# A change to a kernel

A Trainium2 kernel in Tile. Each change is traced through the code before it is run; then its result is given, and at the end why.

## The inputs

From the reference program:

~~~python
D_MODEL = 1024
BATCH = 1
SEQ = 512
DEPTH = 1
D_MIX = D_MODEL
D_LRU = D_MIX // 2
D_ATTN = D_MIX - D_LRU
LRU_BLOCKS = 8
LRU_BLOCK_W = D_LRU // LRU_BLOCKS
CONV_W = 4
LRU_C = 8.0
N_HEADS = 8
HEAD_DIM = D_ATTN // N_HEADS
MOBA_BLOCK = 256
MOBA_TOPK = 3
Q_CHUNK = 16
EPS = 1e-6
D_IN = 2 * D_LRU + 4 * D_ATTN
kernel_name = "hymba_rglru_moba_adaln_layer"
_drawn_inputs = setup_inputs
def setup_inputs(seed: int = 0) -> dict:
    key = jax.random.key(seed)
    ks = jax.random.split(key, 16)
    f32 = jnp.float32
    x = jax.random.normal(ks[0], (BATCH, SEQ, D_MODEL), f32)
    c = jax.random.normal(ks[1], (BATCH, D_MODEL), f32)
    w_ada = jax.random.normal(ks[2], (DEPTH, D_MODEL, 3 * D_MODEL), f32) * D_MODEL ** -0.5
    b_ada = jax.random.normal(ks[3], (DEPTH, 3 * D_MODEL), f32) * 0.01
    norm_g = 1.0 + 0.02 * jax.random.normal(ks[4], (DEPTH, D_MODEL), f32)
    w_in = jax.random.normal(ks[5], (DEPTH, D_MODEL, D_IN), f32) * D_MODEL ** -0.5
    conv_w = jax.random.normal(ks[6], (DEPTH, CONV_W, D_LRU), f32) * CONV_W ** -0.5
    conv_b = jax.random.normal(ks[7], (DEPTH, D_LRU), f32) * 0.01
    lru_wa = jax.random.normal(ks[8], (DEPTH, LRU_BLOCKS, LRU_BLOCK_W, LRU_BLOCK_W), f32) * LRU_BLOCK_W ** -0.5
    lru_ba = jax.random.normal(ks[9], (DEPTH, D_LRU), f32) * 0.01
    lru_wi = jax.random.normal(ks[10], (DEPTH, LRU_BLOCKS, LRU_BLOCK_W, LRU_BLOCK_W), f32) * LRU_BLOCK_W ** -0.5
    lru_bi = jax.random.normal(ks[11], (DEPTH, D_LRU), f32) * 0.01
    a0 = jax.random.uniform(ks[12], (DEPTH, D_LRU), f32, minval=0.9, maxval=0.999)
    lru_lambda = jnp.log(a0) - jnp.log1p(-a0)
    q_norm_g = 1.0 + 0.02 * jax.random.normal(ks[13], (DEPTH, HEAD_DIM), f32)
    k_norm_g = 1.0 + 0.02 * jax.random.normal(ks[14], (DEPTH, HEAD_DIM), f32)
    w_out = jax.random.normal(ks[15], (DEPTH, D_MIX, D_MODEL), f32) * D_MIX ** -0.5
    return {"x": x, "c": c, "w_ada": w_ada, "b_ada": b_ada, "norm_g": norm_g, "w_in": w_in,
            "conv_w": conv_w, "conv_b": conv_b, "lru_wa": lru_wa, "lru_ba": lru_ba,
            "lru_wi": lru_wi, "lru_bi": lru_bi, "lru_lambda": lru_lambda,
            "q_norm_g": q_norm_g, "k_norm_g": k_norm_g, "w_out": w_out}
def setup_inputs(seed=0):
    import zlib
    import numpy as np
    out = dict(_drawn_inputs(seed))
    spreads = {}
    factors = {'b_ada': 4.207,
     'norm_g': 5.327,
     'conv_b': 19.75,
     'lru_ba': 64.0,
     'lru_bi': 60.21,
     'q_norm_g': 8.0,
     'k_norm_g': 8.0}
    for name, (base, spread) in spreads.items():
        noise = np.random.default_rng([zlib.crc32(name.encode()), seed]).standard_normal(out[name].shape)
        drawn = base * np.exp(spread * noise) if base else spread * noise
        out[name] = __import__('jax').numpy.asarray(drawn.astype(out[name].dtype))
    for name, factor in factors.items():
        out[name] = (out[name] * factor).astype(out[name].dtype)
    return out
~~~

## The kernel

This version passes the check below.

~~~python
from collections import deque
from contextlib import ExitStack
import concourse.bass as bass
import concourse.tile as tile
from concourse import mybir
from concourse.masks import make_identity
from concourse._compat import with_exitstack
F32 = mybir.dt.float32
F32R = mybir.dt.float32r
BF16 = mybir.dt.bfloat16
AF = mybir.ActivationFunctionType
ALU = mybir.AluOpType
AX = mybir.AxisListType
MULT, ADD, SUB, MAX = ALU.mult, ALU.add, ALU.subtract, ALU.max
P = 128
S = 512
D = 1024
KT = D // P
NT = S // P
NH = 8
EPS = 1e-6
NEG = -3.0e38
C_C, C_BSH, C_BSC, C_NG, C_CW, C_CB, C_BA, C_LAM, C_GQ, C_GK = 0, 8, 16, 24, 32, 48, 52, 60, 64, 65
NCOL = 66
NSLOT = 71
RESERVE = 10
SAME, SWITCH = 0.13, 0.1
EPS_PICK, ALPHA = 0.2, 0.1
NSTAGE = 3
NC1 = 896
T0, TK, LEAD, NWARM, WSTEP = 15.5, 5.2, 4.0, 18, 0.35
class Buf:
    def __init__(self, name, kind, dt=F32, n=512, bank=None, t=None):
        self.name, self.kind, self.dt, self.n, self.bank, self.t = name, kind, dt, n, bank, t
        self.ops, self.state, self.prev, self.left, self.unit = [], {}, None, 0, None
    def f(self):
        return self.t.bitcast(F32)
class Op:
    def __init__(self, i, fn, costs, out_lat):
        self.i, self.fn, self.costs, self.out_lat = i, fn, costs, out_lat
        self.preds, self.succs, self.bufs = set(), [], []
        self.dl, self.start, self.fin, self.eng = None, None, None, None
class Plan:
    LAT = {"PE": 0.25, "ACT": 0.22, "DVE": 0.2, "POOL": 0.22, "DMA": 2.1}
    def __init__(self, pe_t0, window, dma_window, bias):
        self.bias = bias
        self.ops, self.pe_t, self.banks, self.wides = [], pe_t0, {}, {}
        self.window, self.dma_window = window, dma_window
    def slot(self, name, dt=F32, n=512):
        return Buf(name, "slot", dt, n)
    def bank(self, name, i):
        b = Buf(name, "bank", bank=i)
        b.prev = self.banks.get(i)
        self.banks[i] = b
        return b
    def wide(self, name, i, shape, dt=F32):
        b = Buf(name, "wide", dt, shape)
        b.unit, b.prev = i, self.wides.get(i)
        self.wides[i] = b
        return b
    def op(self, fn, costs, reads=(), writes=(), out_lat=None, dl=None, rel=0.0, window=None, sbuf=None, bulk=False, bias=None, mode="full"):
        o = Op(len(self.ops), fn, costs, out_lat)
        o.mode = mode
        o.bulk, o.bias = bulk, self.bias if bias is None else bias
        o.est, o.sbuf, o.free = rel, True, window
        for lst, wr in ((reads, False), (writes, True)):
            for x in lst:
                b, key = x if isinstance(x, tuple) else (x, None)
                if b.prev is not None and not b.ops:
                    o.preds.update(b.prev.ops)
                for k2, (ws, rs) in b.state.items():
                    if key is None or k2 is None or key == k2:
                        o.preds.update(ws)
                        if wr:
                            o.preds.update(rs)
                if wr:
                    if key is None:
                        b.state = {}
                    b.state[key] = ([o], [])
                else:
                    b.state.setdefault(key, ([], []))[1].append(o)
                if not b.ops or b.ops[-1] is not o:
                    b.ops.append(o)
                o.bufs.append(b)
                if b.kind == "bank":
                    o.sbuf = False
        if sbuf is not None:
            o.sbuf = sbuf
        o.preds.discard(o)
        for p in o.preds:
            p.succs.append(o)
        o.own = "PE" in costs and dl is None
        if "PE" in costs:
            o.dl = o.want = self.pe_t
            self.pe_t += costs["PE"]
        if dl is not None:
            o.dl = dl
        self.ops.append(o)
        return o
    @staticmethod
    def locks(o, e):
        return e == "POOL" or (e == "DVE" and o.sbuf)
    def schedule(self):
        for o in reversed(self.ops):
            c = min(o.costs.values())
            lat = max(self.LAT[e] for e in o.costs)
            best = [s.dl - (0 if "PE" in o.costs and "PE" in s.costs else lat) - c for s in o.succs]
            if o.dl is not None:
                best.append(o.dl)
            o.dl = min(best)
        for o in self.ops:
            seen = []
            for b in o.bufs:
                if b not in seen:
                    seen.append(b)
                    b.left += 1
            o.bufs = seen
            o.np = len(o.preds)
        free = {"slot": [(0.0, i) for i in range(NSLOT)], "stage": [(0.0, i) for i in range(NSTAGE)]}
        eng = {"PE": 0.0, "ACT": 0.0, "DVE": 0.0, "POOL": 0.0, "DMA": 1.0}
        ready = [o for o in self.ops if o.np == 0]
        order, port, late, mode = [], 0.0, 0.0, "full"
        while ready:
            best = None
            for o in ready:
                st = o.est
                ok = True
                need = {}
                for b in o.bufs:
                    if b.kind in free and b.unit is None:
                        need[b.kind] = need.get(b.kind, 0) + 1
                if (need and "PE" not in o.costs) or "DMA" in o.costs:
                    wide = o.free if o.free is not None else self.dma_window if "DMA" in o.costs else self.window
                    st = max(st, o.dl + late - wide)
                for kind, n in need.items():
                    if kind == "slot" and o.bulk and len(free[kind]) < n + RESERVE:
                        ok = False
                        break
                    if len(free[kind]) < n:
                        ok = False
                        break
                    st = max(st, sorted(free[kind])[n - 1][0])
                if not ok:
                    continue
                e, s = min(((e, max(st, eng[e], port if self.locks(o, e) else 0.0)) for e in o.costs),
                           key=lambda es: es[1] + o.costs[es[0]] + o.bias.get(es[0], 0.0))
                if e == "PE" and o.mode != mode:
                    s += SWITCH
                o.cand = (e, s)
                if best is None or s < best[0]:
                    best = (s, o)
            if best is None:
                raise RuntimeError("no buffer left: " + str([[b.name for b in o.bufs] for o in ready][:5]))
            s0, o0 = best
            e0 = o0.cand[0]
            o = min((r for r in ready if getattr(r, "cand", None) and r.cand[0] == e0 and r.cand[1] <= s0 + EPS_PICK),
                    key=lambda r: r.cand[1] + ALPHA * r.dl)
            for r in ready:
                if r is not o:
                    r.cand = None
            e, s = o.cand
            o.eng, o.start, o.fin = e, s, s + o.costs[e]
            eng[e] = o.fin
            if self.locks(o, e):
                port = o.fin
            if e == "PE":
                mode = o.mode
            if e == "PE" and o.own:
                late = max(0.0, s - o.want)
            for b in o.bufs:
                if b.kind in free and b.unit is None:
                    free[b.kind].sort()
                    b.unit = free[b.kind].pop(0)[1]
            for b in o.bufs:
                b.left -= 1
                if b.left == 0 and b.kind in free:
                    free[b.kind].append((max(x.fin for x in b.ops) + 0.1, b.unit))
            ready.remove(o)
            order.append(o)
            for q in o.succs:
                q.np -= 1
                q.est = max(q.est, o.fin + (0 if e == "PE" and "PE" in q.costs else SAME if e in q.costs
                                            else self.LAT[e] + (0.08 if "PE" in q.costs else 0.0)))
                if q.np == 0:
                    ready.append(q)
        order.sort(key=lambda o: (o.start, o.i))
        return order
def c_act(n, ap=0, ps=False):
    return (0.052 if ps else 0.095) + n / 1200 + 0.093 * ap
def c_dve(n, ap=0, ps=False, fast=False):
    return 0.07 + (n / 2 if fast else n) / 960 + 0.065 * ap
def c_tt(n):
    return {"DVE": c_dve(n), "POOL": 0.13 + 0.00225 * n}
def c_mm(n, k=1):
    return k * (0.0133 + n / 2400)
@with_exitstack
def hybrid_layer_kernel(ctx: ExitStack, tc, x, small, bgate, wbd, wad, w1, wp, out):
    nc = tc.nc
    act, dve, pool, pe, sp = nc.scalar, nc.vector, nc.gpsimd, nc.tensor, nc.sync
    ctx.enter_context(tc.manual_schedule())
    cp = ctx.enter_context(tc.tile_pool(name="cp", bufs=1))
    ps = ctx.enter_context(tc.tile_pool(name="ps", bufs=1, space=bass.MemoryType.PSUM))
    pl = Plan(13.0, 26.0, 40.0, {"DVE": 0.5})
    op, slot, bank, wide = pl.op, pl.slot, pl.bank, pl.wide
    def fixed(name, shape, dt=F32):
        return Buf(name, "fixed", t=cp.tile(shape, dt, name=name))
    def copy(dst, d_ap, src, s_ap, n, psum=False, scale=None, reads=(), bulk=False, bias=None):
        ap = 0 if scale is None else 1
        def fn(e):
            if e is act:
                act.activation(d_ap(), s_ap(), AF.Copy, scale=1.0 if scale is None else scale())
            elif scale is None:
                dve.tensor_copy(d_ap(), s_ap())
            else:
                dve.tensor_scalar(d_ap(), s_ap(), scale(), None, op0=MULT)
        return op(fn, {"ACT": c_act(n, ap, psum), "DVE": c_dve(n, ap, psum, not psum)}, [src, *reads], [dst],
                  bulk=bulk, bias=bias)
    def tt(dst, d_ap, a, a_ap, b, b_ap, n, alu, psum=False, dve_only=False):
        def fn(e):
            e.tensor_tensor(d_ap(), a_ap(), b_ap(), op=alu)
        costs = {"DVE": c_dve(n)} if psum or dve_only else c_tt(n)
        return op(fn, costs, [a, b], [dst])
    def split(src, s_ap, n, name, bulk=False, dve_only=False):
        h, l = slot(name + "h", F32R, n), slot(name + "l", F32R, n)
        copy(h, lambda: h.t[:, :n], src, s_ap, n, bulk=bulk)
        tt(l, lambda: l.t[:, :n], src, s_ap, h, lambda: h.f()[:, :n], n, SUB,
           dve_only=dve_only)
        return h, l
    def dma(fn, mb, writes, extra=0.0, **kw):
        ndma[0] += 1
        if ndma[0] < 45 and "dl" not in kw:
            kw["dl"] = 0.001 * ndma[0]
        return op(lambda e: fn(), {"DMA": 0.05 + mb * 2.55 + extra}, [], writes, out_lat=2.0, **kw)
    ndma = [0]
    sm = fixed("sm", [P, NCOL])
    dma(lambda: sp.dma_start(sm.t, small), 0.06, [sm])
    xw = [wide(f"x{i}", i, (2, D)) for i in range(2)]
    for t in range(NT):
        dma(lambda t=t: sp.dma_start(xw[t // 2].t[:, t % 2, :], x[t * P:(t + 1) * P, :]), 0.5, [(xw[t // 2], t)],
            1.0 if t == 2 else 0.1)
    ident, ones = fixed("ident", [P, P]), fixed("ones", [P, P])
    maskf = fixed("maskf", [P, 512])
    warm, nhalf = fixed("warm", [P, 128], BF16), fixed("nhalf", [P, 8])
    op(lambda e: make_identity(nc, ident.t), {"POOL": 0.6}, [], [ident])
    op(lambda e: dve.memset(ones.t, 1.0), {"DVE": 0.1}, [], [ones])
    onesr = fixed("onesr", [P, P], F32R)
    op(lambda e: dve.tensor_copy(onesr.t, ones.t), {"DVE": 0.15}, [ones], [onesr])
    op(lambda e: dve.memset(warm.t, 0.0), {"DVE": 0.1}, [], [warm])
    op(lambda e: dve.memset(nhalf.t, -0.5), {"DVE": 0.1}, [], [nhalf])
    def mk_mask(e):
        pool.memset(maskf.t, 0.0)
        pool.affine_select(maskf.t[:, 384:], maskf.t[:, 384:], pattern=[[-1, P]], compare_op=ALU.is_ge, fill=NEG,
                           base=0, channel_multiplier=1)
    op(mk_mask, {"POOL": 0.8}, [], [maskf])
    def col(base, i=0, n=1):
        return sm.t[:, base + i:base + i + n]
    cs, hb, gqk = fixed("cs", [P, 8]), fixed("hb", [P, 8]), fixed("gqk", [P, 1])
    gm, ga_ = fixed("gm", [P, 8, 2]), fixed("gad", [P, 8, 2])
    op(lambda e: act.activation(cs.t, col(C_C, 0, 8), AF.Tanh, scale=0.5), {"ACT": 0.2}, [sm], [cs])
    def mk_cs(e):
        dve.scalar_tensor_tensor(cs.t, cs.t, 1.0, col(C_C, 0, 8), op0=ADD, op1=MULT)
        dve.tensor_scalar(cs.t, cs.t, 0.5, None, op0=MULT)
    op(mk_cs, {"DVE": 0.2}, [sm], [cs])
    csz = fixed("csz", [P, 8, 32])
    op(lambda e: pool.memset(csz.t, 0.0), {"POOL": 0.3}, [], [csz])
    op(lambda e: dve.tensor_copy(csz.t[:, :, 0:1], cs.t.unsqueeze(2)), {"DVE": 0.1}, [cs], [csz], sbuf=False)
    def mk_gm(e):
        dve.memset(gm.t[:, :, 0:1], 1.0)
        dve.tensor_copy(gm.t[:, :, 1:2], col(C_NG, 0, 8).unsqueeze(2))
        dve.tensor_copy(ga_.t[:, :, 0:1], col(C_BSH, 0, 8).unsqueeze(2))
        dve.scalar_tensor_tensor(ga_.t[:, :, 1:2], col(C_BSC, 0, 8).unsqueeze(2), 1.0, gm.t[:, :, 1:2], op0=ADD,
                                 op1=MULT)
    op(mk_gm, {"DVE": 0.4}, [sm], [gm, ga_], sbuf=False)
    op(lambda e: dve.tensor_scalar(hb.t, col(C_BA, 0, 8), 0.5, None, op0=MULT), {"DVE": 0.1}, [sm], [hb], sbuf=False)
    op(lambda e: dve.scalar_tensor_tensor(gqk.t, col(C_GQ), 0.125, col(C_GK), op0=MULT, op1=MULT),
       {"DVE": 0.1}, [sm], [gqk], sbuf=False)
    nl, ex, den, z, z2, po = (fixed(n_, [P, 4]) for n_ in ("nl", "ex", "den", "zz", "z2", "po"))
    sp4, sn4 = fixed("sp4", [P, 4]), fixed("sn4", [P, 4])
    lam = col(C_LAM, 0, 4)
    def sp_a(e):
        dve.tensor_scalar(nl.t, lam, -1.0, None, op0=MULT)
        dve.tensor_tensor(ex.t, lam, nl.t, op=MAX)
    op(sp_a, {"DVE": 0.2}, [sm], [nl, ex], sbuf=False)
    op(lambda e: act.activation(ex.t, ex.t, AF.Exp, scale=-1.0), {"ACT": 0.2}, [], [ex])
    def tiny(fn, reads, writes, n=1, rel=0.0):
        op(lambda e: fn(), {"DVE": 0.13 * n}, reads, writes, sbuf=False, rel=rel)
    tiny(lambda: dve.tensor_scalar(den.t, ex.t, 2.0, None, op0=ADD), [ex], [den])
    tiny(lambda: dve.reciprocal(den.t, den.t), [], [den])
    tiny(lambda: dve.tensor_tensor(z.t, ex.t, den.t, op=MULT), [ex, den], [z])
    tiny(lambda: dve.tensor_tensor(z2.t, z.t, z.t, op=MULT), [z], [z2])
    tiny(lambda: dve.tensor_scalar(po.t, z2.t, 2.0 / 17.0, None, op0=MULT), [z2], [po])
    for d in (15, 13, 11, 9, 7, 5, 3):
        tiny(lambda d=d: dve.scalar_tensor_tensor(po.t, po.t, 2.0 / d, z2.t, op0=ADD, op1=MULT), [z2], [po])
    tiny(lambda: dve.scalar_tensor_tensor(po.t, po.t, 2.0, z.t, op0=ADD, op1=MULT), [z], [po])
    tiny(lambda: dve.tensor_scalar(nl.t, nl.t, 0.0, None, op0=MAX), [], [nl])
    tiny(lambda: dve.tensor_tensor(sp4.t, po.t, nl.t, op=ADD), [po, nl], [sp4])
    tiny(lambda: dve.tensor_scalar(sn4.t, sp4.t, -4.0, None, op0=MULT), [sp4], [sn4])
    tiny(lambda: dve.tensor_scalar(sp4.t, sp4.t, 4.0, None, op0=MULT), [], [sp4])
    xs = [wide(f"xs{i}", 2 + i, (4, S)) for i in range(2)]
    x_ring = deque([0, 1, 2, 6, 7])
    EDL = 9.0
    for t in range(NT):
        w = xw[t // 2]
        ss, r, nh = fixed(f"ss{t}", [P, 2]), fixed(f"r{t}", [P, 1]), 1 if t < 2 else 2
        for i in range(nh):
            def sq(e, t=t, w=w, ss=ss, i=i, n=D // nh):
                junk = xs[1].t.rearrange("p k s -> p (k s)")[:, (t % 2) * D + i * n:(t % 2) * D + (i + 1) * n]
                src = w.t[:, t % 2, i * n:(i + 1) * n]
                if e is act:
                    act.activation(junk, src, AF.Square, accum_out=ss.t[:, i:i + 1])
                else:
                    dve.scalar_tensor_tensor(junk, src, 1.0, src, op0=MULT, op1=MULT, accum_out=ss.t[:, i:i + 1])
            op(sq, {"ACT": c_act(D // nh, 1) + 0.1 * nh, "DVE": c_dve(D // nh) + 0.15}, [(w, t)],
               [(xs[1], ("j", t % 2, i)), (ss, i)], bias={})
        def ms(e, ss=ss, r=r, nh=nh):
            if nh == 2:
                dve.tensor_tensor(r.t, ss.t[:, 0:1], ss.t[:, 1:2], op=ADD)
            dve.tensor_scalar(r.t, r.t if nh == 2 else ss.t[:, 0:1], 1.0 / D, EPS, op0=MULT, op1=ADD)
        op(ms, {"DVE": 0.1 * nh}, [ss], [r], sbuf=False)
        op(lambda e, r=r: pool.tensor_tensor(r.t, r.t, nhalf.t[:, 0:1], op=ALU.pow), {"POOL": 0.5}, [nhalf], [r])
        def xr_(e, t=t, w=w, r=r):
            v = w.t[:, t % 2, :]
            dve.tensor_scalar(v, v, r.t, None, op0=MULT)
        op(xr_, {"DVE": c_dve(D, 1, fast=True)}, [r], [(w, t)])
    def x_tr(t, i):
        x_ring.rotate(-1)
        b, w = bank(f"xT{t}{i}", x_ring[-1]), xw[t // 2]
        def fn(e):
            for k in range(4):
                c0 = (4 * i + k) * P
                pe.transpose(b.t[:, k * P:(k + 1) * P], w.t[:, t % 2, c0:c0 + P], ident.t)
        op(fn, {"PE": 0.45}, [(w, t), ident], [b], dl=EDL + t + 7.0 * i)
        src = lambda: b.t.rearrange("p (k s) -> p k s", k=4)
        dst = lambda: xs[i].t[:, :, t * P:(t + 1) * P]
        copy((xs[i], t), dst, b, src, 512, psum=True, reads=[(xs[i], ("j", u, h)) for u in (0, 1) for h in (0, 1)] if i else [],
             bias={})
    NA, NB = 512, NC1 - 512
    warm_ps2 = bank("warm2", 5)
    T_ = [T0 + TK * i for i in range(KT)]
    GROUPS, PEADA = ((0,), (1,), (2,), (3, 4), (5, 6), (7,)), (4, 1, 0)
    for i in range(NWARM):
        op(lambda e: [pe.matmul(warm_ps2.t[:, :P], warm.t, warm.t, start=True, stop=True) for _ in range(4)],
           {"PE": 0.4}, [warm], [warm_ps2], dl=40.0, rel=1.0 + WSTEP * i)
    pl.pe_t = 11.0
    misc = bank("misc", 3)
    acc1 = []
    gs = fixed("gs", [P, 8, 2])
    hh, hl, ada, W1 = [None] * KT, [None] * KT, {}, {}
    def load_ada(i):
        ks = GROUPS[i]
        n = len(ks)
        nd = KT // n
        acc = slot(f"ada{i}", n=256 * n)
        part = bank(f"adap{i}", PEADA[i]) if i < len(PEADA) else None
        for r in range(n):
            st = Buf(f"st{i}{r}", "stage")
            for q in range(2):
                dma(lambda st=st, q=q, r=r: sp.dma_start(st.t[:, q * 1024:(q + 1) * 1024],
                                                         wad[ks[0] + r, :, q * 1024:(q + 1) * 1024]), 0.5, [(st, q)],
                    (0.1, 0.3, 0.1)[i] if i < 3 else 0.0)
            if part is not None:
                for q in range(2):
                    def mm(e, q=q, st=st):
                        for j in range(4):
                            d = 4 * q + j
                            pe.matmul(part.t[32 * j:32 * j + 32, :256], csz.t[:, d, :],
                                      st.t[:, d * 256:(d + 1) * 256], start=q == 0, stop=q == 1,
                                      tile_position=(0, 32 * j))
                    op(mm, {"PE": 0.55}, [(st, q), csz], [part], dl=T_[ks[0]] - 5 + q, mode="col32")
                op(lambda e: act.activation(acc.t[:, :256], part.t[:, :256], AF.Copy), {"ACT": c_act(256, 0, True)},
                   [part], [acc], dl=T_[ks[0]] - 3.5)
                continue
            for j in range(nd):
                def stt(e, st=st, j=j, d=nd * r + j):
                    w, c_ = st.t[:, j * 256 * n:(j + 1) * 256 * n], cs.t[:, d:d + 1]
                    if d == 0:
                        dve.tensor_scalar(acc.t[:, :256 * n], w, c_, None, op0=MULT)
                    else:
                        dve.scalar_tensor_tensor(acc.t[:, :256 * n], w, c_, acc.t[:, :256 * n], op0=MULT, op1=ADD)
                op(stt, {"DVE": c_dve(256 * n, 1, fast=r + j == 0)}, [(st, j * 2 // nd), cs], [acc])
        for q, k in enumerate(ks):
            ada[k] = (acc, 256 * q)
    def load_w(k):
        a, b = slot(f"wa{k}"), slot(f"wb{k}", n=NB)
        dma(lambda: sp.dma_start(a.t, w1[k, :, :512]), 0.25, [a])
        dma(lambda: sp.dma_start(b.t[:, :NB], w1[k, :, 512:]), 0.25 * NB / 512, [b])
        W1[k] = (split(a, lambda: a.t, 512, f"wA{k}", dve_only=k < 2),
                 split(b, lambda: b.t[:, :NB], NB, f"wB{k}", dve_only=k < 2))
    def gs_make(k, n):
        def mm(e):
            for k2 in range(k, k + n):
                acc, c0 = ada[k2]
                for o in (0, 1):
                    pe.matmul(misc.t[:, 2 * k2 + o:2 * k2 + o + 1], acc.t[:, c0 + o * P:c0 + (o + 1) * P],
                              ones.t[:, 0:1], start=True, stop=True)
        op(mm, {"PE": 0.43 * n}, [ada[k][0], ones], [(misc, k)], dl=T_[k] - LEAD)
        g = gs.t[:, k:k + n, :]
        def mk(e):
            m = misc.t[:, 2 * k:2 * (k + n)].rearrange("p (k o) -> p k o", o=2)
            dve.tensor_tensor(g, m, gm.t[:, k:k + n, :], op=MULT)
            dve.tensor_tensor(g, g, ga_.t[:, k:k + n, :], op=ADD)
        op(mk, {"DVE": 0.25}, [(misc, k), gm, ga_], [(gs, k)], sbuf=False)
    def h_make(k):
        src = lambda: xs[k // 4].t[:, k % 4, :]
        key = next(ks[0] for ks in GROUPS if k in ks)
        sh, g = gs.t[:, k, 0:1], gs.t[:, k, 1:2]
        hf = slot(f"hf{k}")
        xkeys = [(xs[k // 4], t) for t in range(NT)]
        def mk_h(dst, e):
            if e is act:
                act.activation(dst.t, src(), AF.Identity, bias=sh, scale=g)
            else:
                dve.tensor_scalar(dst.t, src(), g, sh, op0=MULT, op1=ADD)
        op(lambda e: mk_h(hf, e), {"ACT": c_act(512, 2)}, [*xkeys, (gs, key)], [hf])
        hh[k], hl[k] = slot(f"h{k}h", F32R), slot(f"h{k}l", F32R)
        if k < 2:
            op(lambda e: mk_h(hh[k], e), {"DVE": c_dve(512, 2, fast=True)}, [*xkeys, (gs, key)], [hh[k]])
        else:
            op(lambda e: act.activation(hh[k].t, hf.t, AF.Copy) if e is act else dve.tensor_copy(hh[k].t, hf.t),
               {"ACT": c_act(512), "DVE": c_dve(512, fast=True)}, [hf], [hh[k]])
        tt(hl[k], lambda: hl[k].t, hf, lambda: hf.t, hh[k], lambda: hh[k].f(), 512, SUB, dve_only=k < 2)
    def mm1(k, j, terms):
        g, c0 = (0, j * P) if j < 4 else (1, (j - 4) * P)
        acc, (wh, wl) = acc1[j], W1[k][g]
        todo = [((wh, hh[k]), (wl, hh[k]), (wh, hl[k]))[i] for i in terms]
        def fn(e):
            for i, (a, b) in zip(terms, todo):
                pe.matmul(acc.t, a.t[:, c0:c0 + P], b.t, start=k == 0 and i == 0, stop=k == KT - 1 and i == 2)
        op(fn, {"PE": c_mm(512, len(terms))}, [*{t for ab in todo for t in ab}], [acc])
    load_ada(0)
    load_w(0)
    for t in range(NT):
        for i in range(2):
            x_tr(t, i)
    load_ada(1)
    gs_make(0, 1)
    h_make(0)
    load_w(1)
    load_ada(2)
    acc1 += [bank(f"xl{j}", 4 + j) for j in range(4)] + [bank(f"gl{j}", j) for j in range(NC1 // P - 4)]
    gs_make(1, 1)
    h_make(1)
    load_w(2)
    load_ada(3)
    for k in range(KT):
        pl.pe_t = T_[k]
        if k + 3 < KT:
            load_w(k + 3)
        if k in (1, 3):
            load_ada((k + 7) // 2)
        nj = len(acc1)
        for i, (j, terms) in enumerate([(j, (0, 1)) for j in range(nj)] + [(j, (2,)) for j in range(nj)]):
            mm1(k, j, terms)
            if i == 1 and k + 2 < KT:
                ks = next(g for g in GROUPS if k + 2 in g)
                if k + 2 == ks[0]:
                    gs_make(k + 2, len(ks))
                h_make(k + 2)
    xl_ps, gl_ps = acc1[:4], acc1[4:]
    def w_piece(i, n=4):
        st = Buf(f"wp{i}", "stage")
        dma(lambda: sp.dma_start(st.t[:, :n * 512], wp[i, :, :n * 512]), 0.25 * n, [st])
        return [split(st, lambda j=j: st.t[:, j * 512:(j + 1) * 512], 512, f"w{i}_{j}", True) for j in range(n)]
    gacc, gbc = [], []
    GW = 60.0
    def gate_acc():
        for hf in range(2):
            g = slot(f"ga{hf}")
            op(lambda e, g=g: pool.memset(g.t, 0.0), {"POOL": 0.5}, [], [g], window=GW)
            dma(lambda g=g, hf=hf: sp.dma_start(g.t[0:1, :], bgate[:, hf * 512:(hf + 1) * 512]), 0.01, [g], window=GW)
            gacc.append(g)
        for i in range(4):
            st = Buf(f"wg{i}", "stage")
            dma(lambda st=st, i=i: sp.dma_start(st.t, wp[4 + i]), 1.0, [st], window=GW)
            for dd in range(2):
                for hf in range(2):
                    def stt(e, st=st, dd=dd, hf=hf, d=2 * i + dd):
                        w = st.t[:, dd * 1024 + hf * 512:dd * 1024 + (hf + 1) * 512]
                        dve.scalar_tensor_tensor(gacc[hf].t, w, cs.t[:, d:d + 1], gacc[hf].t, op0=MULT, op1=ADD)
                    op(stt, {"DVE": c_dve(512, 1)}, [st, cs], [gacc[hf]])
    def gate_bc(b_):
        for hf in range(2):
            b = bank(f"gb{hf}", b_[hf])
            g_h, g_l = split(gacc[hf], lambda hf=hf: gacc[hf].t, 512, f"gas{hf}")
            def mm(e, b=b, g_h=g_h, g_l=g_l):
                pe.matmul(b.t, onesr.t, g_h.t, start=True, stop=False)
                pe.matmul(b.t, onesr.t, g_l.t, start=False, stop=True)
            op(mm, {"PE": c_mm(512, 2)}, [onesr, g_h, g_l], [b])
            g = slot(f"gbc{hf}")
            copy(g, lambda g=g: g.t, b, lambda b=b: b.t, 512, psum=True)
            gbc.append(g)
    def z_half(accs, wk, natural, first, hooks=()):
        for a, acc in enumerate(accs):
            for j in range(4):
                kt = (0 if first else 4) + j
                wh, wl = wk[j]
                def fn(e, a=a, acc=acc, j=j, kt=kt, wh=wh, wl=wl):
                    for p, (hx, wx) in enumerate(((hh, wh), (hl, wh), (hh, wl))):
                        s0, s1 = first and j == 0 and p == 0, (not first) and j == 3 and p == 2
                        if natural:
                            pe.matmul(acc.t, hx[kt].t[:, a * P:(a + 1) * P], wx.t, start=s0, stop=s1)
                        else:
                            pe.matmul(acc.t, wx.t[:, a * P:(a + 1) * P], hx[kt].t, start=s0, stop=s1)
                op(fn, {"PE": c_mm(512, 3)}, [hh[kt], hl[kt], wh, wl], [acc])
            if a < len(hooks) and hooks[a] is not None:
                hooks[a]()
    wb_ = slot("wbd")
    dma(lambda: sp.dma_start(wb_.t, wbd), 0.25, [wb_], dl=35.0)
    wbh, wbl = split(wb_, lambda: wb_.t, 512, "wbd")
    xc, gg, ti, aa_, wv, yl = ([None] * 4 for _ in range(6))
    def conv(j):
        c = xc[j] = slot(f"xc{j}")
        op(lambda e: act.activation(c.t, xl_ps[j].t, AF.Identity, bias=col(C_CB, j), scale=col(C_CW, 12 + j)),
           {"ACT": c_act(512, 2, True)}, [xl_ps[j], sm], [c])
        for lag in (1, 2, 3):
            op(lambda e, lag=lag: dve.scalar_tensor_tensor(
                c.t[:, lag:], xl_ps[j].t[:, :S - lag], col(C_CW, 4 * (3 - lag) + j), c.t[:, lag:], op0=MULT, op1=ADD),
               {"DVE": c_dve(512, 1, True)}, [xl_ps[j], sm], [c])
    def silu2(src, name):
        g = slot(name)
        op(lambda e: act.activation(g.t, src.t, AF.Tanh, scale=0.5), {"ACT": c_act(512, 0, True)}, [src], [g])
        op(lambda e: dve.scalar_tensor_tensor(g.t, g.t, 1.0, src.t, op0=ADD, op1=MULT), {"DVE": c_dve(512, 0, True)},
           [src], [g])
        return g
    def gates(j, b_):
        pb = [bank(f"pr{j}{i}", b_[i]) for i in range(2)]
        xs_h, xs_l = split(xc[j], lambda: xc[j].t, 512, f"xcs{j}")
        def mm(e):
            for i, (w, v_) in enumerate(((wbh, xs_h), (wbl, xs_h), (wbh, xs_l))):
                for q in range(2):
                    r = slice(64 * q, 64 * q + 64)
                    pe.matmul(pb[q].t, w.t[r, j * P:(j + 1) * P], v_.t[r, :], start=i == 0, stop=i == 2)
        op(mm, {"PE": c_mm(512, 3)}, [wbh, wbl, xs_h, xs_l], pb, mode="row")
        tr, t_ = slot(f"tr{j}"), slot(f"t_{j}")
        ti[j], aa_[j], wv[j] = slot(f"ti{j}"), slot(f"aa{j}"), slot(f"wv{j}")
        for i, dst in enumerate((tr, ti[j])):
            for q in range(2):
                def th(e, i=i, q=q, dst=dst):
                    r = slice(64 * i, 64 * i + 64)
                    act.activation(dst.t[64 * q:64 * q + 64, :], pb[q].t[r, :], AF.Tanh,
                                   bias=hb.t[r, 2 * j + q:2 * j + q + 1], scale=0.5)
                op(th, {"ACT": c_act(512, 1, True)}, [(pb[q], i), hb], [(dst, q)])
        op(lambda e: act.activation(aa_[j].t, tr.t, AF.Exp, bias=sn4.t[:, j:j + 1], scale=sn4.t[:, j:j + 1]),
           {"ACT": c_act(512, 2)}, [tr, sn4], [aa_[j]])
        op(lambda e: act.activation(t_.t, tr.t, AF.Tanh, bias=sp4.t[:, j:j + 1], scale=sp4.t[:, j:j + 1]),
           {"ACT": c_act(512, 2)}, [tr, sp4], [t_])
        tt(wv[j], lambda: wv[j].t, aa_[j], lambda: aa_[j].t, aa_[j], lambda: aa_[j].t, 512, MULT)
        def w_(e):
            dve.scalar_tensor_tensor(wv[j].t, wv[j].t, 1.0, t_.t, op0=ADD, op1=MULT)
            dve.memset(wv[j].t[:, 0:1], 1.0)
        op(w_, {"DVE": c_dve(512) + 0.07}, [t_], [wv[j]])
        op(lambda e: dve.scalar_tensor_tensor(ti[j].t, ti[j].t, 1.0, xc[j].t, op0=ADD, op1=MULT),
           {"DVE": c_dve(512)}, [xc[j]], [ti[j]])
    def lru_sqrt():
        def fn(e):
            for j in range(4):
                act.activation(wv[j].t, wv[j].t, AF.Sqrt, scale=1.0 / 16.0)
        op(fn, {"ACT": 4 * c_act(512) + 2.6}, [], [*wv])
    def lru_scan(j):
        w, c = wv[j], xc[j]
        tt(w, lambda: w.t, w, lambda: w.t, ti[j], lambda: ti[j].t, 512, MULT)
        op(lambda e: dve.tensor_tensor_scan(c.t, aa_[j].t, w.t, 0.0, op0=MULT, op1=ADD), {"DVE": 1.13},
           [aa_[j], w], [c])
    def lru_out(j):
        c = xc[j]
        tt(c, lambda: c.t, c, lambda: c.t, gg[j], lambda: gg[j].t, 512, MULT)
        yl[j] = split(c, lambda: c.t, 512, f"yl{j}")
    qTh, qTl, kTh, kTl = (wide(n_, i, (4, S), F32R) for i, n_ in enumerate(("qTh", "qTl", "kTh", "kTl")))
    qn = {}
    def qk_norm(src, key):
        sq = slot(f"n{key[0]}{key[1]}")
        m = fixed(f"ms{key[0]}{key[1]}", [P, 8])
        def r3(a):
            return a.rearrange("p (h d) -> p h d", h=NH)
        op(lambda e: act.activation(sq.t, src.t, AF.Square), {"ACT": c_act(512, 0, True)}, [src], [sq])
        def red(e):
            dve.tensor_reduce(m.t, r3(sq.t), axis=AX.X, op=ADD)
            dve.tensor_scalar(m.t, m.t, 1.0 / 64.0, EPS, op0=MULT, op1=ADD)
        op(red, {"DVE": 0.8}, [sq], [m], sbuf=False)
        op(lambda e: pool.tensor_tensor(m.t, m.t, nhalf.t, op=ALU.pow), {"POOL": 1.65}, [nhalf], [m])
        op(lambda e: dve.tensor_tensor(r3(sq.t), r3(src.t), m.t.unsqueeze(2).to_broadcast([P, NH, 64]), op=MULT),
           {"DVE": c_dve(512, 0, True)}, [src, m], [sq])
        qn[key] = sq
    def qk_tr(key, b_):
        which, t = key
        b = bank(f"T{which}{t}", b_)
        s_ = qn.pop(key)
        def fn(e):
            for hp in range(4):
                pe.transpose(b.t[:, hp * P:(hp + 1) * P], s_.t[:, hp * P:(hp + 1) * P], ident.t)
        op(fn, {"PE": 0.44}, [s_, ident], [b])
        th, tl = (kTh, kTl) if which == "k" else (qTh, qTl)
        def src():
            return b.t.rearrange("p (h s) -> p h s", h=4)
        def dst(x_):
            return x_[:, :, t * P:(t + 1) * P]
        sc = (lambda: gqk.t) if which == "k" else None
        copy((th, t), lambda: dst(th.t), b, src, 512, psum=True, scale=sc, reads=[gqk])
        op(lambda e: dve.scalar_tensor_tensor(dst(tl.t), src(), gqk.t if which == "k" else 1.0, dst(th.f()),
                                              op0=MULT, op1=SUB), {"DVE": c_dve(512, 1, True)},
           [b, (th, t), gqk], [(tl, t)])
    vt, gga, ya, Pb, Tb, pv, yy, wo = [], [None] * 4, {}, {}, {}, {}, {}, []
    t_ring, u_ring = deque([1, 2]), deque([0])
    def take(ring):
        ring.rotate(-1)
        return ring[-1]
    def st_qk(a, hp):
        for t in (a + 1, a):
            n = (t + 1) * P
            bb = [bank(f"S{t}{hp}{e_}", 4 + 2 * (t - a) + e_) for e_ in range(2)]
            def fn(e, t=t, n=n, bb=bb):
                for i, (x_, y_) in enumerate(((qTh, kTh), (qTh, kTl), (qTl, kTh))):
                    for e_ in range(2):
                        r = slice(64 * e_, 64 * e_ + 64)
                        pe.matmul(bb[e_].t[:, :n], x_.t[r, hp, t * P:(t + 1) * P], y_.t[r, hp, 0:n], start=i == 0,
                                  stop=i == 2)
            op(fn, {"PE": c_mm(n, 3)}, [(qTh, t), (qTl, t)]
               + [(x_, i) for x_ in (kTh, kTl) for i in range(t + 1)], bb, mode="row")
            for e_ in range(2):
                softmax(t, hp, e_, n, bb[e_])
    def softmax(t, hp, e_, n, b):
        st = fixed(f"st{t}{hp}{e_}", [P, 3])
        p_ = slot(f"P{t}{hp}{e_}")
        op(lambda e: dve.tensor_tensor_reduce(p_.t[:, :n], b.t[:, :n], maskf.t[:, 512 - n:], -1.0, -NEG, op0=ADD,
                                              op1=ALU.min, accum_out=st.t[:, 0:1]),
           {"DVE": c_dve(n) + 0.08}, [b, maskf], [p_, (st, 0)])
        op(lambda e: act.activation(p_.t[:, :n], p_.t[:, :n], AF.Exp, bias=st.t[:, 0:1], scale=-1.0,
                                    accum_out=st.t[:, 1:2]),
           {"ACT": c_act(n, 2)}, [(st, 0)], [p_, (st, 1)])
        op(lambda e: dve.reciprocal(st.t[:, 2:3], st.t[:, 1:2]), {"DVE": 0.08}, [(st, 1)], [(st, 2)], sbuf=False)
        def scl(e):
            if e is act:
                act.activation(p_.t[:, :n], p_.t[:, :n], AF.Copy, scale=st.t[:, 2:3])
                return
            e.tensor_scalar(p_.t[:, :n], p_.t[:, :n], st.t[:, 2:3], 1.0, op0=MULT, op1=MULT)
        op(scl, {"POOL": 0.24 + n / 1200, "DVE": c_dve(n, 1, fast=True), "ACT": c_act(n, 1)}, [(st, 2)], [p_])
        Pb[t, hp, e_] = p_
    def st_tr(a, hp):
        for e_ in range(2):
            lo, hi = Pb.pop((a, hp, e_)), Pb.pop((a + 1, hp, e_))
            for c in range((a + 2) // 2):
                b, pt = bank(f"PT{a}{hp}{e_}{c}", take(t_ring)), slot(f"pt{a}{hp}{e_}{c}")
                todo = [(256 * (kb % 2) + 128 * i, kb, p_) for kb in (2 * c, 2 * c + 1)
                        for i, p_ in enumerate((lo, hi)) if kb <= a]
                if 2 * c + 1 > a:
                    todo.append((256, a + 1, hi))
                def fn(e, b=b, todo=todo):
                    for o_, kb, p_ in todo:
                        pe.transpose(b.t[:, o_:o_ + P], p_.t[:, kb * P:(kb + 1) * P], ident.t)
                op(fn, {"PE": 0.109 * len(todo)}, [lo, hi, ident], [b])
                n = 128 * len(todo)
                copy(pt, lambda pt=pt, n=n: pt.t[:, :n], b, lambda b=b, n=n: b.t[:, :n], n, psum=True)
                Tb.setdefault((a, hp), {})[e_, c] = pt
    def st_pv(a, hp):
        if hp % 2 == 0:
            pv[a] = bank(f"pv{a}{hp}", 3)
            yy[a] = slot(f"y{a}{hp}")
        pt, b, y_, h0 = Tb.pop((a, hp)), pv[a], yy[a], 256 * (hp % 2)
        def fn(e):
            for kb in range(a + 2):
                n, o_ = (256, 0) if kb <= a else (128, 128)
                for e_ in range(2):
                    hd = 2 * hp + e_
                    pe.matmul(b.t[64 * e_:64 * e_ + 64, h0 + o_:h0 + o_ + n], vt[kb].t[:, hd * 64:(hd + 1) * 64],
                              pt[e_, kb // 2].t[:, 256 * (kb % 2):256 * (kb % 2) + n], start=kb == 0, stop=kb == a + 1)
        op(fn, {"PE": 0.26 + 0.435 * (a + 1)}, [*pt.values(), *vt[:a + 2]], [(b, hp)], mode="col")
        op(lambda e: dve.scalar_tensor_tensor(y_.t[:, h0:h0 + 256], b.t[:, h0:h0 + 256], 0.5,
                                              gga[hp].t[:, a * P:(a + 2) * P], op0=MULT, op1=MULT),
           {"DVE": c_dve(256)}, [(b, hp), gga[hp]], [(y_, hp)])
        if hp % 2 == 1:
            ya[a, hp // 2] = split(y_, lambda: y_.t, 512, f"ya{a}{hp}")
    def unit(t, dh, c=0, cn=512, last=False):
        b = bank(f"u{t}{dh}{c}", take(u_ring))
        a = t - t % 2
        for kt in range(KT):
            wh, wl = wo[dh][kt]
            if kt < 4:
                (yh, yl_), c0 = yl[kt], t * P
            else:
                (yh, yl_), c0 = ya[a, (kt - 4) // 2], 256 * (kt % 2) + (t - a) * P
            def fn(e, wh=wh, wl=wl, yh=yh, yl_=yl_, c0=c0, kt=kt):
                for i, (y_, w) in enumerate(((yh, wh), (yl_, wh), (yh, wl))):
                    pe.matmul(b.t[:, :cn], y_.t[:, c0:c0 + P], w.t[:, c:c + cn], start=kt == 0 and i == 0,
                              stop=kt == KT - 1 and i == 2)
            op(fn, {"PE": c_mm(cn, 3)}, [wh, wl, yh, yl_], [b])
        tmp = slot(f"o{t}{dh}{c}")
        o = dh * 512 + c
        tt(tmp, lambda: tmp.t[:, :cn], b, lambda: b.t[:, :cn], gbc[dh], lambda: gbc[dh].t[:, c:c + cn], cn, MULT,
           psum=True)
        xr = slot(f"xr{t}{dh}{c}")
        dma(lambda: sp.dma_start(xr.t[:, :cn], x[t * P:(t + 1) * P, o:o + cn]), 0.25 * cn / 512, [xr], window=12.0)
        tt(tmp, lambda: tmp.t[:, :cn], xr, lambda: xr.t[:, :cn], tmp, lambda: tmp.t[:, :cn], cn, ADD, dve_only=last)
        op(lambda e: sp.dma_start(out[t * P:(t + 1) * P, o:o + cn], tmp.t[:, :cn]), {"DMA": 0.7 * cn / 512}, [tmp], [],
           out_lat=2.0, dl=pl.pe_t + 3.0)
    def g_tile(w4, name):
        b = bank(name, take(u_ring))
        for kt in range(KT):
            wh, wl = w4[kt // 4]
            def fn(e, kt=kt, wh=wh, wl=wl):
                c0 = (kt % 4) * P
                for p, (hx, wx) in enumerate(((hh, wh), (hl, wh), (hh, wl))):
                    pe.matmul(b.t, wx.t[:, c0:c0 + P], hx[kt].t, start=kt == 0 and p == 0,
                              stop=kt == KT - 1 and p == 2)
            op(fn, {"PE": c_mm(512, 3)}, [hh[kt], hl[kt], wh, wl], [b])
        return silu2(b, name)
    for j in range(4):
        conv(j)
    for j in range(3):
        gg[j] = silu2(gl_ps[j], f"gg{j}")
    zb = [3, 0, 1, 2]
    kb_ = [bank(f"k{t}", zb[t]) for t in range(4)]
    z_half(kb_, w_piece(0), True, True, [None, None, None, lambda: (gates(0, (4, 5)), gates(1, (6, 7)))])
    z_half(kb_, w_piece(1), True, False, [None, None, lambda: (gates(2, (4, 5)), gates(3, (6, 7)))])
    for t in range(4):
        qk_norm(kb_[t], ("k", t))
    qb_ = [bank(f"q{t}", zb[t]) for t in range(4)]
    z_half(qb_, w_piece(2), True, True, [None] + [lambda t=t: qk_tr(("k", t), 4 + t) for t in range(3)])
    lru_sqrt()
    z_half(qb_, w_piece(3), True, False, [lambda: qk_tr(("k", 3), 7)])
    for t in range(4):
        qk_norm(qb_[t], ("q", t))
    for j in range(4):
        lru_scan(j)
    vb = [bank(f"v{t}", zb[t]) for t in range(4)]
    z_half(vb, w_piece(8), True, True, [None] + [lambda t=t: qk_tr(("q", 3 - t), 4 + t) for t in range(3)])
    z_half(vb, w_piece(9), True, False, [lambda: qk_tr(("q", 0), 7)])
    for t in range(4):
        v_ = slot(f"vt{t}")
        copy(v_, lambda v_=v_: v_.t, vb[t], lambda t=t: vb[t].t, 512, psum=True)
        vt.append(v_)
    gate_acc()
    filler = deque()
    def gate_tiles(i, names):
        def first(i=i):
            wk = w_piece(i, 2 * len(names))
            for h_, (lst, j) in enumerate(names):
                filler.append(lambda h_=h_, lst=lst, j=j, wk=wk: lst.__setitem__(
                    j, g_tile(wk[2 * h_:2 * h_ + 2], f"g{i}{h_}")))
        return first
    groups = [gate_tiles(10, ((gga, 0), (gga, 1))), gate_tiles(11, ((gga, 2), (gga, 3))),
              gate_tiles(12, ((gg, 3),))]
    def fill():
        if not filler and groups:
            groups.pop(0)()
        if filler:
            filler.popleft()()
    items = [(a, hp) for a in (2, 0) for hp in range(4)]
    st_qk(*items[0])
    fill()
    for i in range(len(items)):
        if i + 1 < len(items):
            st_qk(*items[i + 1])
        fill()
        if i < 3:
            fill()
        if i == 2:
            gate_bc((3, 3))
            for j in range(4):
                lru_out(j)
            for dh in range(2):
                wo.append(w_piece(13 + 2 * dh) + w_piece(14 + 2 * dh))
        st_tr(*items[i])
        st_pv(*items[i])
        if i == 3:
            filler += [lambda t=t, dh=dh: unit(t, dh) for t in (3, 2) for dh in (0, 1)]
    while filler:
        fill()
    u_ring = deque([4, 5, 0])
    unit(1, 0)
    unit(1, 1)
    unit(0, 0)
    unit(0, 1, 0, 256)
    unit(0, 1, 256, 256, True)
    handle = {"PE": pe, "ACT": act, "DVE": dve, "POOL": pool, "DMA": sp}
    n = 0
    for o in pl.schedule():
        for b in o.bufs:
            if b.t is None:
                n += 1
                if b.kind == "bank":
                    b.t = ps.tile([P, 512], F32, name=f"{b.name}_{n}", tag=f"b{b.bank}", bufs=1)
                elif b.kind == "wide":
                    b.t = cp.tile([P, *b.n], b.dt, name=f"{b.name}_{n}", tag=f"wide{b.unit}", bufs=1)
                else:
                    w = b.n if b.kind == "slot" else 2048
                    b.t = cp.tile([P, w], b.dt, name=f"{b.name}_{n}", tag=f"{b.kind}{b.unit}", bufs=1)
        o.fn(handle[o.eng])
def kernel(**inputs):
    import numpy as np
    import concourse.bacc as _bacc
    from concourse.bass_utils import run_bass_kernel_spmd as _run
    A = {n: np.asarray(v) for n, v in inputs.items()}
    x = np.ascontiguousarray(A["x"][0])
    w_ada, w_in, w_out = A["w_ada"][0], A["w_in"][0], A["w_out"][0]
    b_ada = A["b_ada"][0]
    def cols(v):
        return v.reshape(-1, P).T
    cw = A["conv_w"][0]
    gate_b = np.concatenate([A[n][0].reshape(NH, 64).T for n in ("lru_ba", "lru_bi")])
    small = np.concatenate(
        [cols(A["c"][0]), cols(b_ada[:D]), cols(b_ada[D:2 * D]), cols(A["norm_g"][0])]
        + [cols(cw[i]) for i in range(4)]
        + [cols(A["conv_b"][0]), gate_b, cols(A["lru_lambda"][0]),
           cols(np.tile(A["q_norm_g"][0], 2)), cols(np.tile(A["k_norm_g"][0], 2))], axis=1)
    bgate = b_ada[2 * D:].reshape(1, D)
    wbd = np.concatenate([np.stack(A[n][0], axis=1).reshape(64, 4, 2, 64) for n in ("lru_wa", "lru_wi")], axis=3)
    wbd = wbd.transpose(2, 0, 1, 3).reshape(P, 512)
    wa = w_ada.reshape(KT, P, 3, KT, P)
    wa_ss = wa[:, :, :2].transpose(3, 1, 0, 2, 4)
    pairs = wa_ss[3:7].reshape(2, 2, P, 2, 4, 256).transpose(0, 3, 2, 4, 1, 5)
    wad = np.concatenate([wa_ss[:3].reshape(3, P, 2048), pairs.reshape(4, P, 2048), wa_ss[7:].reshape(1, P, 2048)])
    w1 = w_in.reshape(KT, P, 3072)[:, :, :NC1]
    wi = w_in.reshape(KT, P, 3072).transpose(1, 0, 2)
    def group(w):
        w = w.reshape(P, -1, 2048)
        return [w[:, i] for i in range(w.shape[1])]
    def tiles(c, n=2):
        t = np.zeros((P, 2, 1024), np.float32)
        for i in range(n):
            t[:, i] = wi[:, :, c + i * P:c + (i + 1) * P].reshape(P, -1)
        return [t.reshape(P, 2048)]
    gate_w = wa[:, :, 2].reshape(KT, P, D).transpose(1, 0, 2)
    wo = w_out.reshape(KT, P, D).transpose(1, 0, 2)
    pieces = (group(wi[:, :, 1536:2048]) + group(wi[:, :, 1024:1536]) + group(gate_w)
              + group(wi[:, :, 2048:2560]) + tiles(2560) + tiles(2816) + tiles(896, 1) + group(wo[:, :, :512])
            + group(wo[:, :, 512:]))
    wp = np.stack(pieces)
    nc = _bacc.Bacc("TRN2", target_bir_lowering=False, num_devices=1)
    arrays, args = {}, []
    for name, a in (("x", x), ("small", small), ("bgate", bgate), ("wbd", wbd), ("wad", wad), ("w1", w1), ("wp", wp)):
        a = np.ascontiguousarray(a)
        arrays[f"in_{name}_dram"] = a
        args.append(nc.dram_tensor(f"in_{name}_dram", a.shape, mybir.dt.from_np(a.dtype), kind="ExternalInput").ap())
    args.append(nc.dram_tensor("out_0_dram", (S, D), F32, kind="ExternalOutput").ap())
    with tile.TileContext(nc) as tc:
        hybrid_layer_kernel(tc, *args)
    r = _run(nc, [arrays], core_ids=[0])
    return r.results[0]["out_0_dram"].reshape(1, S, D)
~~~

## The check

Each version is built for the chip and then run in the instruction-level simulator with its race detector on. The run must end, and the outputs must be finite and agree with the reference within bounds. A version can fail by a data race, a semaphore race, a deadlock, NaN or inf, wrong values, a read of memory that it has not written, or a refusal by the build. The simulator fills memory that was never written with NaN and refuses most reads of bytes that still belong to an earlier tile. Tile gives a tile its slot at its first write; tiles of one tag take their slots in the order in which the code first writes them, while other ready work may be reordered; a deadlock over slots is found when the kernel is built.

## Change 1, to the kernel above

~~~diff
--- before.py
+++ after.py
@@ -66,7 +66,7 @@
         for lst, wr in ((reads, False), (writes, True)):
             for x in lst:
                 b, key = x if isinstance(x, tuple) else (x, None)
-                if b.prev is not None and not b.ops:
+                if b.prev is not None:
                     o.preds.update(b.prev.ops)
                 for k2, (ws, rs) in b.state.items():
                     if key is None or k2 is None or key == k2:
@@ -604,26 +604,34 @@
     def take(ring):
         ring.rotate(-1)
         return ring[-1]
-    def st_qk(a, hp):
-        for t in (a + 1, a):
-            n = (t + 1) * P
-            bb = [bank(f"S{t}{hp}{e_}", 4 + 2 * (t - a) + e_) for e_ in range(2)]
-            def fn(e, t=t, n=n, bb=bb):
-                for i, (x_, y_) in enumerate(((qTh, kTh), (qTh, kTl), (qTl, kTh))):
-                    for e_ in range(2):
-                        r = slice(64 * e_, 64 * e_ + 64)
-                        pe.matmul(bb[e_].t[:, :n], x_.t[r, hp, t * P:(t + 1) * P], y_.t[r, hp, 0:n], start=i == 0,
-                                  stop=i == 2)
-            op(fn, {"PE": c_mm(n, 3)}, [(qTh, t), (qTl, t)]
-               + [(x_, i) for x_ in (kTh, kTl) for i in range(t + 1)], bb, mode="row")
+    def st_qk(a, hps):
+        for hp in hps:
+            bb = {}
             for e_ in range(2):
-                softmax(t, hp, e_, n, bb[e_])
-    def softmax(t, hp, e_, n, b):
+                if a:
+                    for t in (a + 1, a):
+                        bb[t, e_] = (bank(f"S{t}{hp}{e_}", 4 + 2 * (t - a) + e_), 0)
+                else:
+                    b = bank(f"S{hp}{e_}", 4 + 2 * (hp - hps[0]) + e_)
+                    bb[1, e_], bb[0, e_] = (b, 0), (b, 2 * P)
+            for t in (a + 1, a):
+                n = (t + 1) * P
+                def fn(e, t=t, n=n, hp=hp, bb=bb):
+                    for i, (x_, y_) in enumerate(((qTh, kTh), (qTh, kTl), (qTl, kTh))):
+                        for e_ in range(2):
+                            r, (b, c0) = slice(64 * e_, 64 * e_ + 64), bb[t, e_]
+                            pe.matmul(b.t[:, c0:c0 + n], x_.t[r, hp, t * P:(t + 1) * P], y_.t[r, hp, 0:n],
+                                      start=i == 0, stop=i == 2)
+                op(fn, {"PE": c_mm(n, 3)}, [(qTh, t), (qTl, t)] + [(x_, i) for x_ in (kTh, kTl) for i in range(t + 1)],
+                   [(bb[t, e_][0], t) for e_ in range(2)], mode="row")
+                for e_ in range(2):
+                    softmax(t, hp, e_, n, *bb[t, e_])
+    def softmax(t, hp, e_, n, b, c0):
         st = fixed(f"st{t}{hp}{e_}", [P, 3])
         p_ = slot(f"P{t}{hp}{e_}")
-        op(lambda e: dve.tensor_tensor_reduce(p_.t[:, :n], b.t[:, :n], maskf.t[:, 512 - n:], -1.0, -NEG, op0=ADD,
-                                              op1=ALU.min, accum_out=st.t[:, 0:1]),
-           {"DVE": c_dve(n) + 0.08}, [b, maskf], [p_, (st, 0)])
+        op(lambda e: dve.tensor_tensor_reduce(p_.t[:, :n], b.t[:, c0:c0 + n], maskf.t[:, 512 - n:], -1.0, -NEG,
+                                              op0=ADD, op1=ALU.min, accum_out=st.t[:, 0:1]),
+           {"DVE": c_dve(n) + 0.08}, [(b, t), maskf], [p_, (st, 0)])
         op(lambda e: act.activation(p_.t[:, :n], p_.t[:, :n], AF.Exp, bias=st.t[:, 0:1], scale=-1.0,
                                     accum_out=st.t[:, 1:2]),
            {"ACT": c_act(n, 2)}, [(st, 0)], [p_, (st, 1)])
@@ -744,7 +752,7 @@
             groups.pop(0)()
         if filler:
             filler.popleft()()
-    items = [(a, hp) for a in (2, 0) for hp in range(4)]
+    items = [(2, (hp,)) for hp in range(4)] + [(0, (0, 1)), (0, (2, 3))]
     st_qk(*items[0])
     fill()
     for i in range(len(items)):
@@ -759,8 +767,11 @@
                 lru_out(j)
             for dh in range(2):
                 wo.append(w_piece(13 + 2 * dh) + w_piece(14 + 2 * dh))
-        st_tr(*items[i])
-        st_pv(*items[i])
+        a, hps = items[i]
+        for hp in hps:
+            st_tr(a, hp)
+        for hp in hps:
+            st_pv(a, hp)
         if i == 3:
             filler += [lambda t=t, dh=dh: unit(t, dh) for t in (3, 2) for dh in (0, 1)]
     while filler:
~~~

### Trace

1. The diff, hunk by hunk.
   - `Plan.op`: the condition `and not b.ops` goes. Every op on a buffer with a `prev` (banks and wides) now takes `b.prev.ops` as predecessors.
   - `st_qk(a, hps)`: takes a tuple of head pairs. For `a == 2` the banks are 4..7 as before. For `a == 0` there is one bank per (hp, e_), with t=1 at column 0 and t=0 at column `2 * P`. Writes are keyed `(bank, t)`.
   - `softmax`: gains `c0`, reads `b.t[:, c0:c0 + n]`, and reads with key `(b, t)`.
   - `items`: six entries instead of eight. The last two carry hps (0,1) and (2,3).
   - Loop tail: `st_tr` for all hps, then `st_pv` for all hps.

2. Can the wider `prev` rule form a cycle? `b.prev.ops` is read while op `o` is being created, so it holds only earlier ops, plus `o` itself if one op touches both buffers, which `o.preds.discard(o)` removes. All edges point backwards in creation order. `preds` is a set, so `p.succs.append(o)` adds each edge once and `np = len(o.preds)` matches. No cycle is possible, and no counter fails to reach 0.

3. Is the rule needed by the new keys? Bank `S00` (bank 4) has QK ops keyed 1 and 0. The t=0 op conflicts with no state of key 1, so under the old condition it had no link to the previous owner `S223`-style tile and could be emitted before that tile's last read. Now both keyed ops follow all of `prev.ops`. Those are complete: for bank 4 the previous owner is `S230`, whose QK op and softmax reader were both created in `st_qk(2, (3,))`. The name `S223` above is corrected here: with `f"S{t}{hp}{e_}"`, t=2, hp=3, e_=0 the owner is `S230`.

4. Banks by hand.
   - Item (2,(0,)): t=3 gives 6 and 7; t=2 gives 4 and 5.
   - Item (0,(0,1)): hp 0 gives 4+0+e_ = 4, 5; hp 1 gives 4+2+e_ = 6, 7.
   - Item (0,(2,3)): hp 2 gives 4, 5 (hps[0]=2); hp 3 gives 6, 7.
   - Afterwards `u_ring = deque([4, 5, 0])` hands out 4 first. `unit` writes its bank unkeyed and its `prev` is `S20`, whose four ops (two QK, two softmax) all become predecessors. No tile of tag `b4` is first written while the earlier one still has uses in the emitted order.

5. Columns. For t=1, n=256 gives columns 0..255. For t=0, n=128 gives 256..383. They are disjoint and 1536 bytes lies inside a 2 KiB bank. The mask slice is `maskf.t[:, 256:]` for t=1 and `[:, 384:]` for t=0, of widths 256 and 128, equal to the score widths. The causal triangle sits in the last 128 columns in both cases.

6. Does the second `start` in one bank destroy the first sum? The Trainium skill (PSUM) says that a `first_mm` matmul clears the written-bits of the whole 2 KiB bank over the quadrants written, and leaves the data. Each `fn` issues its three passes i=0,1,2 for both e_ with nothing between, since an op is emitted whole. So when the t=0 group opens in bank 4, the t=1 group has already had i=2, or has not begun. Either order on PE leaves no half-open group. Softmax then reads data, not bits. The sums are intact.

7. Do row tiles meet in one bank? e_=0 uses rows 0..63 and writes only `bb[t, 0]` (4 or 6). e_=1 uses rows 64..127 and writes only 5 or 7. Sharing is between t values of the same e_, so the same row tile writes the bank twice. The skill's hazard for different row tiles in one bank does not arise.

8. May PE write t=0 at columns 256..383 while DVE reads t=1 at 0..255 of the same bank? The Plan has no edge between the keys. The tile is a single `ps.tile([P, 512])`, and Tile's dependency tracking serialises two engines on one bank within a tensor, whatever the columns. The semaphores follow from emission order, in which either sequence gives the same data. The collision is closed there.

9. Late binding. `fn` binds `t, n, hp, bb` as defaults, and `bb = {}` is created anew per hp. Inside `fn`, `b, c0` are local. `softmax` gets its own `b, c0, t` through parameters, so its lambdas hold the right ones. `bank` names get `_{n}` appended, and `fixed(f"st{t}{hp}{e_}")` is still made once per triple.

10. The item loop.
   - The fill before the loop makes gga[0]. i=0 makes gga[1] and gga[2]; i=1 makes gga[3] and gg[3].
   - `st_pv(2, 0)` needs gga[0] and `st_pv(2, 3)` needs gga[3], and both are present. `lru_out(3)` at i=2 finds gg[3].
   - At i=3, ya[2,0] and ya[2,1] exist and four units are queued. i=4 and i=5 run units (3,0) and (3,1); `while filler` runs (2,0) and (2,1). None is lost by having six items.

11. Transposes and PV for a pair. `Pb` is keyed (t, hp, e_) and `Tb` (a, hp), so doing both `st_tr` calls first overwrites nothing. For a=0, `range(1)` gives one PT tile per e_: lo at 0, hi at 128, hi block 1 at 256, width 384. `st_pv(0,0)` creates bank 3 and `yy[0]`; `st_pv(0,1)` adds columns 256..511 and splits. This is repeated for 2 and 3. The PT banks alternate through `t_ring`, with `prev` ordering them.

12. Can the 71 slots run out? Late in the kernel: yl 8, wo 32, gbc 2, vt 4, gga 4, ya[2] 4, which is 54. P tiles of both last items, if all are live, add 16, which is 70. The P tiles are released by the PE transposes, which need a bank but no new slot, before the `pt` copies ask for slots. Then 4 `pt`, a `y` and two split halves fit in what was freed. Once both have their slots, the unit temporaries `tmp` and `xr` drain to DMA without needing further slots. Would `wo` crowd this out? Its high halves are `bulk` and stop at RESERVE 10. The greedy order cannot be worked out on paper, so a "no buffer left" error keeps a small chance, but no circular wait is visible.

13. Forecast. No certain fault was found. The riskiest new access is the t=0 score group in the bank that holds unread t=1 scores. It is closed by the whole-op group with its own `start`/`stop`, by Tile's bank tracking, and by the widened `o.preds.update(b.prev.ops)`. The residual risk is slot exhaustion when the build runs the Plan. A pass is expected.

Verdict before the run: it passes the check (chance of passing: 85 in 100).

### Result

The version passed the check. It also gave the right result on a Trainium2 chip.

## Why change 1 passed

A near version deadlocked:

~~~text
DeadlockException: Deadlock detected!
Tile xr300_372_1978 (needed by I-1979, InstDMACopy from kernel.py::699) is waiting for a slot of tag 'slot3' of pool 'cp' (bufs=1); all of that tag's slots are held by aa0_285_1568.
Tile S220_305_1655 (needed by I-1657, InstMatmult from kernel.py::623) is waiting for a slot of tag 'b4' of pool 'ps' (bufs=1); all of that tag's slots are held by S00_281_1553.
If the tiles on a line above must be live at the same time, raise bufs= for their tag or give some of them another tag.
  line 846, in kernel: with tile.TileContext(nc) as tc:
~~~

From that version to this one:

~~~diff
--- before.py
+++ after.py
@@ -67,5 +67,5 @@
             for x in lst:
                 b, key = x if isinstance(x, tuple) else (x, None)
-                if b.prev is not None and not b.ops:
+                if b.prev is not None:
                     o.preds.update(b.prev.ops)
                 for k2, (ws, rs) in b.state.items():
~~~

For `a == 0`, one bank tile now takes two PE groups under different keys: `(b, 1)` and `(b, 0)`. With `and not b.ops`, only the first op on that tile took `b.prev.ops`. The t=0 op found `b.ops` filled and no state under key 0, so nothing in the Plan placed it after the bank's earlier owners.

The near version's message shows the result: `S220` waits for tag `b4`, held by `S00`. In creation order `S220` precedes `S230`, and `S230` precedes `S00`, so a write of `S00` was emitted too early. Its t=1 ops still had to follow `S230`, so `S00` could not be released before `S220` was written. Likely that early op is the t=0 QK op; the message does not name it. The `slot3` line, with `xr300` behind `aa0`, is likely a consequence of the stalled order.

With `if b.prev is not None:` both keyed ops follow every op of `S230`, whose own ops follow `S220` through `prev`. The deciding rule comes from the code (Plan edges constrain the emission order, which `tc.manual_schedule()` keeps on each engine) and from the message (one slot per tag).

Sharing the bank is sound for values: each `fn` closes its three passes before another group opens, and the Trainium skill's PSUM page says `first_mm` clears bits, not data. The version also gave the right result on the chip.

The trace in hindsight. The forecast was right. Step 3 decided it: without the widened rule the keyed t=0 op had no link to the previous owner, whose name it set right as `S230`. Step 4 carried that through to the handover from `S20` to the first `unit` on bank 4. Step 12 left slot exhaustion open because the greedy order was not worked out on paper; the passing build settles that it does not occur for this schedule. Step 8 rested on Tile's same-bank tracking, and the pass and the chip result agree with it.

To carry over. When a PSUM tile with one slot per tag gets several ops under separate dependency keys, check that each keyed op, not only the first, is ordered after all uses of the bank's previous tile.
